# A change to a kernel

A Trainium2 kernel in raw Bass. Each change is traced through the code before it is run; then its result is given, and at the end why.

## The inputs

From the reference program:

~~~python
D_MODEL = 1024
BATCH = 1
SEQ = 256
DEPTH = 2
GRID_W = 64
CTX_LEN = 256
N_EVEN = (DEPTH + 1) // 2
N_ODD = DEPTH // 2
EPS = 1e-6
ROPE_HEAD_DIM = 64
ROPE_FREQS = ROPE_HEAD_DIM // 4
ROPE_BASE = 10000.0
SC_WIDTH = D_MODEL // 2
DA_HEADS = 4
DA_HEAD_DIM = ROPE_HEAD_DIM
DA_V_DIM = 2 * DA_HEAD_DIM
DA_QK_WIDTH = DA_HEADS * 2 * DA_HEAD_DIM
DA_WIDTH = DA_HEADS * DA_V_DIM
Q_BLOCK = 128
EVEN_SPLITS = (SC_WIDTH, 2 * SC_WIDTH, 3 * SC_WIDTH, 3 * SC_WIDTH + DA_QK_WIDTH, 3 * SC_WIDTH + 2 * DA_QK_WIDTH)
EVEN_IN = 3 * SC_WIDTH + 2 * DA_QK_WIDTH + DA_WIDTH
EVEN_OUT = SC_WIDTH + DA_WIDTH
POOL_WINDOWS = (2, 4, 8, 16)
POOL_RADII = tuple(w // 2 for w in POOL_WINDOWS)
POOL_GROUPS = 4
POOL_WIDTH = D_MODEL // 2
POOL_GROUP_DIM = POOL_WIDTH // POOL_GROUPS
RET_HEADS = 4
RET_QK_DIM = ROPE_HEAD_DIM
RET_V_DIM = 2 * RET_QK_DIM
RET_QK_WIDTH = RET_HEADS * RET_QK_DIM
RET_WIDTH = RET_HEADS * RET_V_DIM
RET_CHUNK = 128
ODD_OUT = POOL_WIDTH + RET_WIDTH
CHUNK = 64
def setup_inputs(seed=0):
    out = dict(first_inputs(seed))
    for name, value in second_inputs(seed + 1).items():
        if name != "x":
            out[name + "_2"] = value
    return out
def setup_inputs(seed=0):
    import zlib
    import numpy as np
    out = dict(_drawn_inputs(seed))
    spreads = {}
    factors = {'da_q_norm': 8.0,
     'da_k_norm': 8.0,
     'da_lq1': 8.0,
     'da_lk1': 8.0,
     'da_lq2': 8.0,
     'da_lk2': 8.0,
     'da_subln_g': 5.304,
     'pool_scale': 5.709,
     'ret_gn_g': 8.0,
     'ffn_conv_b': 8.0,
     'gdn_norm_w_2': 8.0,
     'hgrn_lb_logits_2': 8.0,
     'hgrn_norm_w_2': 8.0,
     'gla_w_gk2_2': 3.185,
     'gla_b_gk_2': 8.0,
     'gla_norm_w_2': 22.282}
    for name, (base, spread) in spreads.items():
        noise = np.random.default_rng([zlib.crc32(name.encode()), seed]).standard_normal(out[name].shape)
        drawn = base * np.exp(spread * noise) if base else spread * noise
        out[name] = __import__('jax').numpy.asarray(drawn.astype(out[name].dtype))
    for name, factor in factors.items():
        out[name] = (out[name] * factor).astype(out[name].dtype)
    return out
~~~

## The kernel

This version passes the check below. Parts that the changes do not touch are left out, as marked.

~~~python
import math
from contextlib import ExitStack, contextmanager
import numpy as np
import concourse.bass as bass
from concourse import mybir
from concourse.alu_op_type import AluOpType as ALU
F32 = mybir.dt.float32
F32R = mybir.dt.float32r
U32 = mybir.dt.uint32
ACT = mybir.ActivationFunctionType
AX_X = mybir.AxisListType.X
P = 128
D = 1024
KC = D // P
T = 256
TC = T // P
FF = 2816
FC = FF // P
# ... lines 19 to 22 left out
SLOTS = 4
AHEAD = SLOTS - 1
# ... lines 25 to 29 left out
HIDDEN_ORDER = list(range(3)) + [j for beside in HIDDEN_BESIDE for j in beside]
BANKS = 4
LEVELS = 7
SUB = 16
# ... lines 34 to 55 left out
    at, n = {}, 0
# ... lines 57 to 62 left out
        at[name] = n
# ... lines 64 to 68 left out
    def __init__(self, sem, ahead=0):
        self.sem, self.ahead, self.tally = sem, ahead, {}
# ... lines 71 to 73 left out
        base, local, reg, per = self._of(who)
        return base + local if reg is None else reg * per + (base + local)
    def inc(self, by=1):
        self._of("sent")[1] += by
        return self.sem, by
    def sent(self):
        return self.sem, self._value("sent") + self.ahead
    def due(self, who, n=1):
        self._of(who)[1] += n
        return self.sem, self._value(who) + self.ahead
    def free(self, who, n=1):
        self._of(who)[1] += n
        return self.sem, self._value(who)
# ... lines 87 to 89 left out
def repeat(eng, trips, *counts):
    with eng.Fori(0, trips) as i:
        for s, who, per in counts:
            t = s._of(who)
            t[0], t[1], t[2], t[3] = t[0] + t[1], 0, i, per
        yield i
    for s, who, per in counts:
        t = s._of(who)
        assert t[1] == per, (who, t, per)
        t[0], t[1], t[2] = t[0] + per * trips, 0, None
def build(nc, a, out, stop=None):
    with ExitStack() as ctx:
# ... lines 102 to 106 left out
        def signal(name, ahead=0):
# ... lines 108 to 115 left out
        X = sb("X", [P, KC, 2 * T])
        M = sb("M", [P, KC, T])
# ... lines 118 to 120 left out
        W = sb("W", [P, 8, 512])
        VC, NV = vector_columns()
        vec = sb("vec", [P, NV])
# ... lines 124 to 134 left out
        small = sb("small", [P, 160])
# ... lines 136 to 139 left out
        with nc.sbuf_tensor("Pj", [P, 24, 2 * T], F32) as Pj:
            pass
        Fs = sb("Fs", [P, 24, 2 * T], F32R)
# ... lines 143 to 148 left out
        P2 = Pj[:, :, :].rearrange("p c (a t) -> p (c a) t", a=2)
# ... lines 150 to 157 left out
        gb = psum("gb", [P, BANKS, 512])
        mb = psum("mb", [P, 4, 512])
# ... lines 160 to 181 left out
        gemm_out = signal("gemm_out")
        gemm_taken = signal("gemm_taken", BANKS)
# ... lines 184 to 279 left out
        gain_rows = signal("gain_rows")
        late_normed = signal("late_normed")
        mean_kept = signal("mean_kept")
        first_loaded = signal("first_loaded")
# ... lines 284 to 297 left out
        for name, n, kind in plan:
            if kind == "split":
                if not kinds or kinds[-1] == "raw":
                    runs.append(0)
# ... lines 302 to 311 stand in the diff
        OUT_ASIDE = {4: SLOTS + 3, 5: SLOTS + 4, 6: SLOTS, 7: SLOTS + 1}
        aside_of.update({first_of[f"{mixer}_out"] + t: w for mixer in ("od", "gdn0", "hgrn", "gla", "gdn1") if f"{mixer}_out" in first_of for t, w in OUT_ASIDE.items()})
        FIRST_ASIDE = SLOTS + 5
# ... lines 315 to 331 left out
        def _(sp):
# ... lines 333 to 343 left out
            for name, first, n, kind in [(name, *run, kind) for name, n, kind in plan for run in ORDER.get(name, ((0, n),))]:
                down = name.startswith("down")
                src = a[name]
                def load(chunk, part, slot, after):
                    if after is not None:
                        sp.wait_ge(after[0].sem, after[1])
                    blocks = PARTS[part] if down else KC
                    of = src[chunk] if isinstance(chunk, int) else src[bass.ds(chunk, 1)].rearrange("a p n -> p (a n)")
                    sp.dma_start(raw[:, slot, 0:blocks, :].rearrange("p k n -> p (k n)"),
                                 of[:, part * KC * P:(part * KC + blocks) * P]).then_inc(loaded[slot].sem, 16)
                def used(g):
                    if g < 0:
                        return None
                    return (gemm_out, g + 1) if kinds[g] == "raw" else (lo_ready, kinds[:g + 1].count("split"))
                if name == "down0":
                    for t in range(n):
                        by, count = used(start + t - SLOTS)
                        sp.wait_ge(by.sem, count)
                        if t < WIDE:
                            to, of = raw[:, t % SLOTS], src[:, :, t * P:(t + 1) * P].rearrange("m p n -> p m n")
                        else:
                            to = raw[:, t % SLOTS, 0:FC - WIDE, :].rearrange("p k n -> p (k n)")
                            of = src[t - WIDE, :, WIDE * P:FC * P]
# ... lines 367 to 389 stand in the diff
                for t in range(peel):
                    load(t // 3 if down else first + t, t % 3 if down else 0, t % SLOTS, used(start + t - SLOTS))
                with sp.Fori(0, (n - peel) // per) as i:
                    for u in range(per):
                        g, t = start + peel + u - SLOTS, peel + u
                        by, count = used(g)
                        load(i * 4 + t // 3 if down else i * per + (first + t), t % 3 if down else 0, u % SLOTS, (by, i * per + count))
                start += n
            if stop is None:
                for rows in (slice(0, 2), slice(2, 4), slice(4, 6), slice(6, 7), slice(7, 8)):
                    sp.wait_ge(*final_made.due("sp", rows.stop - rows.start))
                    sp.dma_start(out[:, rows, :], X[:, rows, 0:T]).then_inc(*stored.inc(16))
                sp.wait_ge(*stored.sent())
# ... lines 403 to 407 left out
        def pool_levels(pool):
            def step(ins):
                ins.then_inc(*pool_step.inc())
                pool.wait_ge(*pool_step.sent())
            same, upper, part = (X[:, r, T + P:2 * T] for r in range(3))
# ... lines 413 to 431 left out
        def _(pool):
# ... lines 433 to 442 left out
            def load(t, u):
                pool.dma_start(mod_ring[u], (a["mod_later"][t] if isinstance(t, int) else a["mod_later"][bass.ds(t, 1)].rearrange("a p n -> p (a n)"))).then_inc(mod_loaded[u].sem, 16)
# ... lines 445 to 457 left out
            pool.dma_start(M[:, :, :], a["pool_mat"]).then_inc(*later_consts.inc(16))
# ... lines 459 to 462 left out
        class Ahead:
            def __init__(self, n):
                self.n, self.runs, self.left, self.at = n, list(runs), 0, 0
            def begin(self):
# ... lines 467 to 472 stand in the diff
                    slot = slot, aside_of.get(self.at + self.n, slot)
# ... lines 474 to 476 left out
            def skip(self, n):
                self.at += n
                self.left -= n
        ahead = {"act": Ahead(SLOTS), "dve": Ahead(AHEAD)}
# ... lines 481 to 496 left out
        act_counts = ((hi_ready, "sent", BANKS), *((loaded[s], "act", 16) for s in range(SLOTS)), (gemm_out, "act", BANKS),
                      (gemm_taken, "act", BANKS))
        dve_counts = ((lo_ready, "sent", BANKS), (hi_ready, "dve", BANKS), (gemm_out, "dve", BANKS), (gemm_taken, "dve", BANKS))
        def act_tile(act, tiles=1, wait=False):
            for _ in range(tiles):
                here = gemm_out.due("act")
                if wait:
                    act.wait_ge(*here)
                split_hi(act, ahead["act"].next())
# ... lines 506 to 517 stand in the diff
            return nc.tensor.matmul(to, weight_block(w_slot, 1, k), x_hi, start=False, stop=stop)
        def rows_of(k, n):
            return Xs[:, k, 0:n], Xs[:, KC + k, 0:n]
        def pe_group(pe, first, n, ready, order=tuple(range(KC)), rows=rows_of):
            for u in range(first, first + AHEAD):
                pe.wait_ge(*lo_ready.due("pe"))
                pe.wait_ge(*gemm_taken.free("pe"))
            for k in order:
                ready(k)
                for u in range(first, first + AHEAD):
                    last = pe_block(gb[:, u % BANKS, 0:n], u % SLOTS, k, *rows(k, n), k == order[0], k == order[-1])
                    if k == order[-1]:
                        last.then_inc(*gemm_out.inc())
        SEQ = (slice(0, T), slice(T, 2 * T))
# ... lines 532 to 540 left out
        def pe_seq_group(pe, tiles, s, stats_at=None, last=()):
            for k in range(KC):
                pe.wait_ge(*h_ready.due("pe"))
                for u in tiles:
                    done = pe_block(gb[:, u, SEQ[s]], FIRST_ASIDE + u if u < AHEAD else u, k, Xs[:, k, SEQ[s]], Xs[:, KC + k, SEQ[s]], k == 0, k == KC - 1)
                    if k == KC - 1 and u in last:
                        done.then_inc(*gemm_out.inc())
                if k == stats_at:
                    pe_seq_stats(pe, 1)
        def pe_features(pe, tiles, n, ready=None, by_seq=False, gain=False):
            def tile(u):
                pe.wait_ge(*lo_ready.due("pe"))
                pe.wait_ge(*gemm_taken.free("pe"))
                for k in range(KC):
                    last = pe_block(gb[:, u % BANKS, 0:n], u % SLOTS, k, Xs[:, k, 0:n], Xs[:, KC + k, 0:n], k == 0, k == KC - 1)
                last.then_inc(*gemm_out.inc())
            peel = SLOTS if ready or by_seq or tiles == SLOTS else 0
            if gain:
                pe_gained(pe)
                pe_group(pe, 1, n, ready)
            elif ready:
                pe_group(pe, 0, n, ready)
            if by_seq:
                for u in range(AHEAD):
                    pe.wait_ge(*lo_ready.due("pe"))
                    pe.wait_ge(*gemm_taken.free("pe"))
                pe_seq_group(pe, range(AHEAD), 0, stats_at=1)
                pe_seq_group(pe, range(AHEAD), 1, last=range(AHEAD))
            for u in range(SLOTS if gain else AHEAD if ready or by_seq else 0, peel):
                tile(u)
            if tiles > peel:
                with repeat(pe, (tiles - peel) // SLOTS, (gemm_out, "sent", SLOTS), (gemm_taken, "pe", SLOTS), (lo_ready, "pe", SLOTS)):
                    for u in range(SLOTS):
                        tile(u)
        def pe_tokens(pe, tiles, n, halfway=None):
            with repeat(pe, tiles // SLOTS, (gemm_out, "sent", SLOTS), (gemm_taken, "pe", SLOTS), (lo_ready, "pe", SLOTS)):
                for u in range(0, SLOTS, 2):
# ... lines 578 to 581 left out
                    per = n // P // 2
# ... lines 583 to 609 left out
        def pe_out(pe, n, ready, layer_norm=False, warm=5, order=tuple(range(KC)), rows=rows_of, aside={}):
# ... lines 611 to 619 left out
        def pe_out_by_seq(pe, ready, order):
            pe_group(pe, 0, 2 * T, ready, order, lambda k, n: mix_split(k))
            for m in range(AHEAD, KC):
                pe.wait_ge(*lo_ready.due("pe"))
                pe.wait_ge(*gemm_taken.free("pe"))
# ... lines 625 to 628 left out
            for m in BY_SEQ:
                pe.wait_ge(*half_taken.due("pe"))
                for k in range(KC):
                    last = pe_block(gb[:, m % BANKS, SEQ[1]], m % SLOTS, k, mix_split(k)[0][:, SEQ[1]], mix_split(k)[1][:, SEQ[1]], k == 0, k == KC - 1)
                    if m == BY_SEQ[0] and k == 3:
                        pe_seq_stats(pe, 0)
                last.then_inc(*gemm_out.inc())
        def pe_ffn(pe, n, stats, layer_norm=False, warm=5, aside={}, gain=False):
            pe_features(pe, 2 * FC, n, pe_h(pe), gain=gain)
            for m in range(KC):
                pe.wait_ge(*gemm_taken.free("pe"))
                for part, blocks in enumerate(PARTS):
                    slot = aside.get(3 * m + part, (3 * m + part) % SLOTS)
                    pe.wait_ge(*lo_ready.due("pe"))
                    for b in range(blocks):
                        k = KC * part + b
                        if m == 0:
                            pe.wait_ge(*gemm_taken.seen("pe", 2 * FC + 1 - 2 * (k + 1)))
                        last = pe_block(gb[:, m % BANKS, 0:n], slot, b, hid[:, 0, k, :], hid[:, 1, k, :], k == 0, k == FC - 1)
                    last.then_inc(*gemm_out.inc())
            if stats:
                pe_stats(pe, stats, layer_norm)
                pe_warm(pe, warm)
        down_banks = [mb[:, 0, :], mb[:, 1, :], mb[:, 2, :], sbank[:, :]] + [gb[:, u, :] for u in range(BANKS)]
# ... lines 653 to 656 left out
        def pe_ffn0(pe):
            pe_features(pe, 2 * FC, 2 * T, by_seq=True)
            for k in range(WIDE):
                pe.wait_ge(*lo_ready.due("pe"))
                at = HIDDEN_ORDER.index(k)
                pe.wait_ge(*hidden_ready.due("pe", at - HIDDEN_ORDER.index(k - 1) if k else 1))
# ... lines 663 to 708 left out
        def use_table(name):
            if table["now"] != name:
# ... lines 711 to 723 stand in the diff
                    act_tile(act, tiles - 1 if last else tiles)
                act.wait_ge(*gemm_taken.due("act"))
# ... lines 726 to 731 stand in the diff
                    act_tile(act, 1)
            sq_added.due("act")
        def act_out(act, mixer=None):
# ... lines 735 to 737 left out
            for m in range(KC):
# ... lines 739 to 742 left out
                nc.scalar.activation(squares_at(m, T) if m else sq_sum(T), X[:, m, 0:T], ACT.Square, scale=1 / 32).then_inc(*sq_ready.inc())
# ... lines 744 to 748 left out
        def act_seq_norm(act, layer, norm, beside_row, between=None):
# ... lines 750 to 840 left out
        def dve_seq_norm(dve, part, layer, norm, mods_done, beside_row, beside=None, banks=None):
# ... lines 842 to 915 left out
            for k in range(KC):
                if k + 2 < KC:
                    scaled(k + 2, 1)
                low(k, 1)
        GN = T + 2
        def act_gained(act, which, i, m):
            if m == 0:
                at = VC[f"{which}_g"]
                both = vec[:, at:at + VC[f"{which}_b"] - at + 32].rearrange("p (a c) -> p c a", a=2)
                nc.scalar.activation(Pj[:, 0:KC, T:GN], both[:, KC * i:KC * i + KC, :], ACT.Identity)
            nc.scalar.activation(Pj[:, m, 0:T], X[:, m, 0:T], ACT.Identity, scale=ln_gain(which, i, m)[0]).then_inc(*gain_rows.inc())
        def pe_gained(pe):
            pe.wait_ge(*first_loaded.due("pe", 16))
            gemm_taken.free("pe")
            for k in range(KC):
# ... lines 931 to 945 stand in the diff
            return ready
        def link(dve, ins):
            ins.then_inc(*dve_step.inc())
            dve.wait_ge(*dve_step.sent())
# ... lines 950 to 952 left out
        def ln_gain(which, i, m):
            return vcol(f"{which}_g", KC * i + m), vcol(f"{which}_b", KC * i + m)
        def dve_ln(dve, which, i, split=True):
# ... lines 956 to 969 left out
            if split:
                gain, bias = ln_gain(which, i, 0)
# ... lines 972 to 986 left out
        def act_ln(act, which, i, split=True):
            act.wait_ge(*mean_done.due("act"))
            nc.scalar.activation(W[:, 2, 0:T], mb[:, 2, 0:T], ACT.Square, scale=1.0 / D).then_inc(*mean_squared.inc())
            act.wait_ge(*moments.due("act"))
            alink(act, nc.scalar.activation(W[:, 3, 0:T], W[:, 3, 0:T], ACT.Ln, bias=eps[:, 1:2]))
            nc.scalar.activation(W[:, 3, T:2 * T], W[:, 3, 0:T], ACT.Exp, scale=-0.5).then_inc(*rstd_ready.inc())
            for m in range(KC):
                act.wait_ge(*normed.due("act"))
                gain, bias = ln_gain(which, i, m)
                if split:
                    last = nc.scalar.activation(Xs[:, m, 0:T], work[:, m, :], ACT.Identity, bias=bias, scale=gain)
# ... lines 998 to 1004 stand in the diff
# ... lines 1005 to 1007 left out
            if layer_norm:
                if m > 1:
                    dve.wait_ge(*x_added.sent())
                nc.vector.tensor_tensor(x_sum, X[:, 0, 0:T] if m == 1 else x_sum, X[:, m, 0:T], ALU.add).then_inc(*x_added.inc())
# ... lines 1012 to 1020 left out
        def dve_out(dve, layer=None, mixer=None):
            dve_tile(dve, 4)
            for m in range(KC):
# ... lines 1024 to 1028 left out
                else:
                    nc.vector.scalar_tensor_tensor(out=X[:, m, 0:T], in0=gb[:, m % BANKS, 0:T], scalar=modv[:, layer, 2 * KC + m, 0:1],
                                                   in1=X[:, m, 0:T], op0=ALU.mult, op1=ALU.add).then_inc(*gemm_taken.inc())
                dve_sums(dve, m, T, layer is None)
                if 3 <= m < KC - 1:
                    dve_tile(dve)
# ... lines 1035 to 1041 stand in the diff
                if beside:
                    beside(m)
                dve.wait_ge(*gemm_out.due("dve", tiles))
                gemm_taken.due("dve")
                if layer is None:
                    last = nc.vector.scalar_tensor_tensor(out=X[:, m, 0:T], in0=X[:, m, 0:T], scalar=DN_ALPHA,
                                                          in1=gb[:, m % BANKS, 0:T], op0=ALU.mult, op1=ALU.add)
                else:
                    bank = banks[m] if banks else gb[:, m % BANKS, :]
                    for s in range(n // T):
                        cols = slice(s * T, (s + 1) * T)
                        last = nc.vector.scalar_tensor_tensor(out=X[:, m, cols], in0=bank[:, cols],
                                                              scalar=modv[:, layer, part * KC + m, s:s + 1],
                                                              in1=X[:, m, cols], op0=ALU.mult, op1=ALU.add)
                        if s + 1 < n // T:
                            last.then_inc(*dve_step.inc())
                last.then_inc(*gemm_taken.inc())
# ... lines 1059 to 1064 stand in the diff
                last = m == KC - 1
# ... lines 1066 to 1073 left out
                else:
                    dve_tile(dve)
                    dve.wait_ge(*row_hi.due("dve"))
                    nc.vector.tensor_tensor(Xs[:, KC + m, 0:T], X[:, m, 0:T], Xs[:, m, 0:T], ALU.subtract).then_inc(*h_ready.inc())
# ... lines 1078 to 1084 left out
        def dve_ffn(dve, layer, n, split=True, mods=None, gain=False):
# ... lines 1086 to 1137 left out
        def act_ffn(act, layer, n, split=True, gain=False):
            conv = layer is not None
            use_table(SILU)
            def pair(first=False):
                for u in range(2):
# ... lines 1143 to 1152 left out
                    src = W[:, 6 + u, 0:n] if conv else gb[:, 2 * u, 0:n]
                    nc.scalar.activation(W[:, 4 + u, 0:n], src, ACT.Silu).then_inc(*silu_done.inc())
# ... lines 1155 to 1162 left out
            if last:
# ... lines 1164 to 1178 stand in the diff
                for u in range(0, BANKS, 2):
                    act_tile(act, 2, wait=True)
                    gemm_taken.due("act", 2)
                    for b in range(2):
                        nc.scalar.activation(to(i * 2 + u // 2)[:, b * per:(b + 1) * per, :],
                                             gb[:, u + b, 0:per * T].rearrange("p (t n) -> p t n", n=T), ACT.Identity).then_inc(*gemm_taken.inc())
# ... lines 1185 to 1190 left out
        def gn_sums(pe, which, parts=1, banks=score_banks, start=True):
# ... lines 1192 to 1279 left out
        MOD_TURNS = (range(0, 4), range(4, 6), range(6, 7), range(7, 8))
# ... lines 1281 to 1752 left out
            def tile(u, n):
                pe.wait_ge(*lo_ready.due("pe"))
                pe.wait_ge(*gemm_taken.free("pe"))
                for k in range(KC):
                    last = pe_block(gb[:, u, 0:n], u, k, Xs[:, k, 0:n], Xs[:, KC + k, 0:n], k == 0, k == KC - 1)
                last.then_inc(*gemm_out.inc())
# ... lines 1759 to 1846 left out
        def act_odd_keep(act, t, to, func=ACT.Identity):
# ... lines 1848 to 1984 left out
        OUT_LATE = 28
# ... lines 1986 to 2006 left out
        late = [sbank[:, :], mb[:, 1, :], mb[:, 2, :], mb[:, 0, :]]
        aside = [sbank[:, :], mb[:, 2, :]]
# ... lines 2009 to 2022 left out
        def pe_gdn(pe, i, ready):
            chunk = lambda t: slice(t * P, (t + 1) * P)
            block_of = lambda bank, hh, t: bank[:, (2 * hh + t) * P:(2 * hh + t + 1) * P]
            def tile(n, between=None):
                pe.wait_ge(*lo_ready.due("pe"))
                pe.wait_ge(*gemm_taken.free("pe"))
                for k in range(KC):
                    last = pe_block(gb[:, n % BANKS, 0:T], n % SLOTS, k, Xs[:, k, 0:T], Xs[:, KC + k, 0:T], k == 0, k == KC - 1)
                    if k == KC - 1:
                        last.then_inc(*gemm_out.inc())
                    if between:
                        between(k)
# ... lines 2035 to 2102 left out
            def turn_values(p):
# ... lines 2104 to 2106 left out
                for hh in range(2):
# ... lines 2108 to 2116 stand in the diff
                            last = nc.tensor.matmul(mb[:, 2, 16 * t:16 * t + 16], X[:, k, chunk(t)], w_ba[:, i, k, :],
                                                    start=k == 0, stop=k == KC - 1)
# ... lines 2119 to 2257 left out
        def act_gdn(act, i):
# ... lines 2259 to 2304 left out
            def keep_cols(g):
                act.wait_ge(*rows_out.due("act", 17 if g == 0 else 1))
                nc.scalar.activation(X[:, :, T:2 * T].rearrange("p h (m c) -> p h m c", c=SUB)[:, :, :, 4 * g:4 * g + 4],
                                     late[g].rearrange("p (c h m) -> p h m c", c=4, h=HG), ACT.Identity).then_inc(*rows_act.inc())
            def keep_keys(p):
# ... lines 2310 to 2312 left out
                for hh in range(2):
                    h = 2 * p + hh
                    both = pair_of(aside[p % 2])[:, hh, :]
                    nc.scalar.activation(k_dec[:, h, :], both[:, 0:P], ACT.Identity, scale=e_last[:, h:h + 1])
# ... lines 2317 to 2327 stand in the diff
                    nc.scalar.activation(P2[:, 3 * HG + h, :], gb[:, n % BANKS, 0:T], ACT.Identity).then_inc(*gemm_taken.inc())
# ... lines 2329 to 2335 stand in the diff
                            keep_cols(g)
# ... lines 2337 to 2401 left out
            rows_dve.due("act", 16)
# ... lines 2403 to 2416 stand in the diff
                ba = mb[:, 2, 0:32].rearrange("p (a c) -> p a c", a=2)
# ... lines 2418 to 2493 left out
            def keep_rows(g):
                dve.wait_ge(*rows_out.due("dve"))
                nc.vector.tensor_copy(sub_rows[:, :, 4 * g:4 * g + 4], late[g].rearrange("p (i m) -> p m i", i=4)).then_inc(*rows_dve.inc())
            def decayed_queries():
# ... lines 2498 to 2506 stand in the diff
                if n == 4:
# ... lines 2508 to 2807 left out
        def dve_bounds(dve, m):
            if m == 1:
                col = lambda j: vcol("lb_logits", 8 * j, 8)
                top = small[:, 32:40]
                link(dve, nc.vector.tensor_tensor(top, col(0), col(1), ALU.max))
                for j in (2, 3):
                    link(dve, nc.vector.tensor_tensor(top, top, col(j), ALU.max))
                for j in range(4):
                    last = nc.vector.tensor_tensor(lb[j], col(j), top, ALU.subtract)
                last.then_inc(*dve_a.inc())
            if m == 3:
                dve.wait_ge(*act_a.due("dve"))
                link(dve, nc.vector.tensor_tensor(small[:, 40:48], lb[0], lb[1], ALU.add))
                for j in (2, 3):
                    link(dve, nc.vector.tensor_tensor(small[:, 40:48], small[:, 40:48], lb[j], ALU.add))
                link(dve, nc.vector.reciprocal(small[:, 40:48], small[:, 40:48]))
                link(dve, nc.vector.tensor_tensor(small[:, 48:56], lb[1], small[:, 40:48], ALU.mult))
                link(dve, nc.vector.tensor_scalar(small[:, 56:64], small[:, 48:56], -1.0, 1.0, ALU.mult, ALU.add))
                link(dve, nc.vector.tensor_scalar(small[:, 64:72], small[:, 56:64], -1.0, None, ALU.mult))
        def act_bounds(act, m):
            if m == 2:
                act.wait_ge(*dve_a.due("act"))
# ... lines 2830 to 2836 stand in the diff
            pe.wait_ge(*gate_log.due("pe"))
# ... lines 2838 to 2840 left out
            last.then_inc(*gate_turned.inc())
# ... lines 2842 to 2848 stand in the diff
            act_keep(act, 8, lambda i: P2[:, bass.ds(i, 1), :], lambda s: s[:, 0:T], ACT.Silu)
# ... lines 2850 to 2856 left out
                nc.scalar.activation(Xs[:, 2 * b:2 * b + 2, T:2 * T], score_banks[b].rearrange("p (a c) -> p a c", a=2), ACT.Identity).then_inc(*gate_hi.inc())
# ... lines 2858 to 2864 stand in the diff
                link(dve, nc.vector.tensor_scalar(k, k, 1.0, None, ALU.add))
# ... lines 2866 to 2888 left out
        gate_y = mb[:, 0:2, :]
# ... lines 2890 to 2896 stand in the diff
            pe_features(pe, 8, T)
# ... lines 2898 to 2901 left out
            pe_tokens(pe, 4, T)
# ... lines 2903 to 2909 stand in the diff
            act_keep(act, 8, lambda i: P2[:, bass.ds(i + 16, 1), :], lambda s: s[:, 0:T], ACT.Silu)
# ... lines 2911 to 2916 left out
            nc.scalar.activation(Xs[:, 0:4, T:2 * T], M[:, 0:4, :], ACT.Identity).then_inc(*gate_hi.inc())
            act_gla_core(act, z)
# ... lines 2919 to 2925 stand in the diff
            dve_pass(dve, 4)
# ... lines 2927 to 2930 left out
            nc.vector.tensor_tensor(Xs[:, KC:KC + 4, T:2 * T], M[:, 0:4, :], Xs[:, 0:4, T:2 * T], ALU.subtract).then_inc(*gate_lo.inc())
# ... lines 2932 to 2935 left out
        def _(pe):
# ... lines 2937 to 2946 left out
            for i, mixer in second:
# ... lines 2948 to 2954 stand in the diff
            if "ev_in" in names:
# ... lines 2956 to 2968 left out
            for i, mixer in second:
                if f"{mixer}_in" in names:
                    {"hgrn": act_hgrn, "gla": act_gla}.get(mixer, lambda e: act_gdn(e, i // 3))(act)
                    act_out(act, mixer=i)
# ... lines 2973 to 2979 stand in the diff
            dve.wait_ge(*vec_in.due("dve", 16))
# ... lines 2981 to 3001 left out
            for i, mixer in second:
                if f"{mixer}_in" in names:
# ... lines 3004 to 3006 left out
                    if i == 0:
# ... lines 3008 to 3014 stand in the diff
    halves = ((i[:, None] // 64) == (i[None, :] // 64)).astype(np.float32)
# ... lines 3016 to 3054 left out
    up = lambda w: f(w.reshape(KC, P, 2, FC, P).transpose(3, 2, 1, 0, 4).reshape(2 * FC, P, KC * P))
# ... lines 3056 to 3065 left out
    r["ev_in"] = tile(np.concatenate([w[:, 1536:3072], w[:, 512:1536], w[:, 0:512]], 1))
# ... lines 3067 to 3074 left out
    r["hgrn_in"], r["hgrn_out"] = tile(np.concatenate([w[:, 1024:2048], w[:, 0:1024], w[:, 2048:]], 1)), tile(v["hgrn_w_out_2"][0])
    w = v["gla_w_in_2"][0]
    r["gla_in"], r["gla_out"] = tile(w[:, :3072]), tile(v["gla_w_out_2"][0])
# ... lines 3078 to 3088 left out
    vec = {
        "c": np.stack([v["c"][0].reshape(KC, P), v["c_ctx"].reshape(KC, P)], 2).transpose(1, 0, 2).reshape(P, 16),
        "mod_b": col(v["mod_b"]), "norm1_g": col(v["norm1_g"]), "norm2_g": col(v["norm2_g"]), "sc_conv": taps(v["sc_conv_w"][0]),
        "q_norm": np.concatenate([v["da_q_norm"][0]] * 2)[:, None], "k_norm": np.concatenate([v["da_k_norm"][0]] * 2)[:, None],
        "lam": lam, "subln": col(v["da_subln_g"]), "pool_scale": col(v["pool_scale"]), "ret_gn": col(v["ret_gn_g"]),
        "decay": np.concatenate([rows(v["ret_decay_f"]), rows(v["ret_decay_b"])], 1),
# ... lines 3095 to 3100 left out
    at, n = vector_columns()
# ... lines 3102 to 3116 left out
~~~

## The check

Each version is built for the chip and then run in the instruction-level simulator with its race detector on. The run must end, and the outputs must be finite and agree with the reference within bounds. A version can fail by a data race, a semaphore race, a deadlock, NaN or inf, wrong values, a read of memory that it has not written, or a refusal by the build. The simulator fills memory that was never written with NaN and refuses most reads of bytes that still belong to an earlier tile. The race detector takes semaphore waits and drains, with what follows from them, as order. Queue order serves between TensorE's matmuls and transposes, except in the row-tile case below; on another engine it does not order a compute instruction's write after an earlier compute instruction's read, whatever the distance. It also counts as data races, when nothing orders them, two engines on one PSUM bank and 32-partition quadrant, reads included; two matmuls from different row tiles of one tiling mode into one bank and quadrant; and two Pool instructions in which different Q7 cores both read or both write the same 16 partitions, the cores being counted from each operand's start partition. A wait on an engine's compute instruction covers its earlier compute instructions. Most reads of SBUF or PSUM bytes last written under another tensor's name are refused, padding included.

## Change 1, to the kernel above

~~~diff
--- before.py
+++ after.py
@@ -302,10 +302,12 @@
                 runs[-1] += n
             kinds += [kind] * n
         first_of = {name: sum(p[1] for p in plan[:j]) for j, (name, _, _) in enumerate(plan)}
-        FIRST_LATE = [first_of[name] for name in (f"up_2_{i}" for i in range(4)) if name in first_of]
+        LATE_IN = ("hgrn_in", "gla_in", "gdn1_in")
+        FIRST_LATE = [first_of[name] for name in (*(f"up_2_{i}" for i in range(4)), *LATE_IN) if name in first_of]
         first_raw = Pj[:, 20:22, :].rearrange("p r (b n) -> p r b n", b=4)
         for g in FIRST_LATE:
             kinds[g] = "late"
+        kinds_in = {g: g in [first_of[name] for name in LATE_IN if name in first_of] for g in FIRST_LATE}
         aside_of = {}
         DOWN_ASIDE = {22: SLOTS, 23: SLOTS + 1}
         aside_of.update({first_of[f"down_2_{i}"] + t: w for i in range(4) if f"down_2_{i}" in first_of for t, w in DOWN_ASIDE.items()})
@@ -367,23 +369,25 @@
                         sp.dma_start(to, of).then_inc(loaded[t % SLOTS].sem, 16)
                     start += n
                     continue
-                if name in ("ev_in", "gdn0_in", "gdn1_in"):
+                if name in ("ev_in", "gdn0_in"):
                     for t in range(n):
                         load(even_chunk(t) if name == "ev_in" else gdn_chunk(t), 0, t % SLOTS, used(start + t - SLOTS))
                     start += n
                     continue
                 per = 12 if down else SLOTS
                 if start in FIRST_LATE:
-                    for t in (1, 2, 0, 3, 4, 5, 6, 7):
+                    chunk_of = gdn_chunk if name == "gdn1_in" else lambda t: first + t
+                    for t in (1, 2, 0, 3, *range(4, n if name == "gdn1_in" else 8)):
                         if t:
-                            load(first + t, 0, t % SLOTS, used(start + t - SLOTS))
+                            load(chunk_of(t), 0, t % SLOTS, used(start + t - SLOTS))
                         else:
                             sp.wait_ge(gemm_out.sem, start - KC + AHEAD)
-                            sp.dma_start(first_raw.rearrange("p r b n -> p (r b n)"), src[first]).then_inc(*first_loaded.inc(16))
-                    with sp.Fori(0, (n - 2 * per) // per) as i:
-                        for u in range(per):
-                            by, count = used(start + per + u)
-                            load(i * per + (first + 2 * per + u), 0, u, (by, i * per + count))
+                            sp.dma_start(first_raw.rearrange("p r b n -> p (r b n)"), src[chunk_of(0)]).then_inc(*first_loaded.inc(16))
+                    if name != "gdn1_in" and n > 2 * per:
+                        with sp.Fori(0, (n - 2 * per) // per) as i:
+                            for u in range(per):
+                                by, count = used(start + per + u)
+                                load(i * per + (first + 2 * per + u), 0, u, (by, i * per + count))
                     start += n
                     continue
                 peel = 0 if start >= SLOTS and kinds[start - 1] == kinds[start] else per
@@ -467,6 +471,9 @@
                 self.left, self.at = self.runs.pop(0), 0
             def next(self):
                 if self.at + self.n in FIRST_LATE:
+                    if self.n == SLOTS and kinds_in[self.at + self.n]:
+                        self.skip(1)
+                        return None
                     self.skip(1)
                 slot = (self.at + self.n) % SLOTS if self.left > self.n else None
                 if slot is not None:
@@ -506,12 +513,16 @@
         def dve_tile(dve, tiles=1):
             for _ in range(tiles):
                 split_lo(dve, ahead["dve"].next())
-        def dve_pass(dve, tiles):
-            with repeat(dve, tiles // SLOTS, *dve_counts):
+        def dve_pass(dve, tiles, late=False):
+            if late:
+                dve_tile(dve, SLOTS - 2)
+                gemm_out.due("dve", SLOTS - 1)
+                gemm_taken.due("dve", SLOTS)
+            with repeat(dve, tiles // SLOTS - late, *dve_counts):
                 dve_tile(dve, SLOTS)
                 gemm_out.due("dve", SLOTS)
                 gemm_taken.due("dve", SLOTS)
-            ahead["dve"].skip(tiles - SLOTS)
+            ahead["dve"].skip(tiles - SLOTS * (1 + late))
         def pe_block(to, w_slot, k, x_hi, x_lo, start, stop):
             nc.tensor.matmul(to, weight_block(w_slot, 0, k), x_hi, start=start, stop=False)
             nc.tensor.matmul(to, weight_block(w_slot, 0, k), x_lo, start=False, stop=False)
@@ -711,13 +722,13 @@
                 nc.scalar.preload_act_table_set(name)
                 table["now"] = name
         LN_EXP, SILU = "natural_log_exp_and_others", "silu_and_others"
-        def act_squares(act, n, tiles, beside=None):
+        def act_squares(act, n, tiles, beside=None, late=None):
             use_table(LN_EXP)
             for m in range(KC):
                 last = m == KC - 1
                 if last and tiles > 1:
                     act_tile(act)
-                    for _ in range(2):
+                    for _ in range(2 if late is None else 3):
                         split_hi(act, ahead["act"].next())
                     gemm_out.due("act", 2)
                 else:
@@ -726,6 +737,8 @@
                 if m > 2:
                     act.wait_ge(*sq_added.due("act"))
                 nc.scalar.activation(squares_at(m, n) if m else sq_sum(n), X[:, m, 0:n], ACT.Square, scale=1 / 32).then_inc(*sq_ready.inc())
+                if late is not None:
+                    act_gained(act, "ffn", late, m)
                 if beside:
                     beside(m)
                 if last and tiles == 1:
@@ -931,15 +944,20 @@
                 pe.wait_ge(*gain_rows.due("pe"))
                 last = nc.tensor.matmul(mb[:, 0, 0:GN], first_raw[:, k // 4, k % 4, :], Pj[:, k, 0:GN], start=k == 0, stop=k == KC - 1)
             last.then_inc(*gemm_out.inc())
-        def dve_late_norm(dve):
-            acc, mean, to = mb[:, 0, :], W[:, 2, T:2 * T], W[:, 6, 0:T]
+        late_row = W[:, 7, 0:T]
+        def dve_late_norm(dve, whole=False):
+            acc, mean, to = mb[:, 0, :], W[:, 2, T:2 * T], late_row if whole else W[:, 6, 0:T]
             dve.wait_ge(*gemm_out.due("dve"))
             nc.vector.tensor_scalar(small[:, 158:159], acc[:, T:T + 1], -1.0, None, ALU.mult).then_inc(*dve_step.inc())
             nc.vector.tensor_copy(small[:, 159:160], acc[:, T + 1:T + 2])
             dve.wait_ge(*dve_step.sent())
             dve.wait_ge(*mean_kept.due("dve"))
             link(dve, nc.vector.scalar_tensor_tensor(out=to, in0=mean, scalar=small[:, 158:159], in1=acc[:, 0:T], op0=ALU.mult, op1=ALU.add))
-            nc.vector.tensor_tensor(to, to, W[:, 3, T:2 * T], ALU.mult).then_inc(*late_normed.inc())
+            scaled = nc.vector.tensor_tensor(to, to, W[:, 3, T:2 * T], ALU.mult)
+            if whole:
+                link(dve, scaled)
+                scaled = nc.vector.tensor_scalar(to, to, small[:, 159:160], None, ALU.add)
+            scaled.then_inc(*late_normed.inc())
         def pe_h(pe):
             def ready(k):
                 pe.wait_ge(*h_ready.due("pe"))
@@ -998,7 +1016,7 @@
                 if m or not split:
                     last = nc.scalar.activation(X[:, m, 0:T], work[:, m, :], ACT.Identity, bias=bias, scale=gain)
                 last.then_inc(*(affine if split else final_made).inc())
-            if which == "mix":
+            if split:
                 nc.scalar.activation(W[:, 2, T:2 * T], mb[:, 2, 0:T], ACT.Identity, scale=1.0 / D).then_inc(*mean_kept.inc())
         def dve_sums(dve, m, n, layer_norm):
             sq_ready.due("dve")
@@ -1035,7 +1053,7 @@
             if mixer is not None:
                 nc.vector.memset(small[:, 158:159], 0.0).then_inc(*gemm_taken.inc())
                 dve_tile(dve)
-        def dve_residual(dve, layer, part, n, tiles, beside=None, stats=0, banks=None):
+        def dve_residual(dve, layer, part, n, tiles, beside=None, stats=0, banks=None, late=False):
             for m in range(KC):
                 held = stats and m == KC - 1
                 dve_tile(dve, (tiles if held else tiles - 1) if tiles > 1 else 0 if held else 1)
@@ -1059,6 +1077,9 @@
                 if stats:
                     dve_sums(dve, m, stats, layer is None)
                 if tiles > 1 and not held or tiles == 1 and held:
+                    dve_tile(dve)
+                if late and held:
+                    nc.vector.memset(small[:, 158:159], 0.0).then_inc(*gemm_taken.inc())
                     dve_tile(dve)
         def dve_down1(dve):
             for m in range(KC):
@@ -1164,15 +1185,26 @@
                 for k in range(EARLY):
                     act_hidden(act, k, BANKS)
                 pair()
-        def act_keep(act, chunks, to, src, func=ACT.Identity):
+        def act_late(act):
+            gemm_out.due("act")
+            gemm_taken.due("act")
+            act.wait_ge(*late_normed.due("act"))
+        def act_keep(act, chunks, to, src, func=ACT.Identity, late=False):
             if func == ACT.Silu:
                 use_table(SILU)
-            with repeat(act, chunks // BANKS, *act_counts, (gemm_taken, "sent", BANKS)) as i:
+            if late:
+                act_late(act)
+                nc.scalar.activation(to(0), src(late_row), func)
+                for u in range(1, BANKS):
+                    act_tile(act, 1, wait=True)
+                    gemm_taken.due("act")
+                    nc.scalar.activation(to(u), src(gb[:, u, :]), func).then_inc(*gemm_taken.inc())
+            with repeat(act, chunks // BANKS - late, *act_counts, (gemm_taken, "sent", BANKS)) as i:
                 for u in range(BANKS):
                     act_tile(act, 1, wait=True)
                     gemm_taken.due("act")
-                    nc.scalar.activation(to(i * BANKS + u), src(gb[:, u, :]), func).then_inc(*gemm_taken.inc())
-            ahead["act"].skip(chunks - BANKS)
+                    nc.scalar.activation(to(i * BANKS + (u + BANKS * late)), src(gb[:, u, :]), func).then_inc(*gemm_taken.inc())
+            ahead["act"].skip(chunks - BANKS * (1 + late))
         def act_keep_tokens(act, tiles, n, to):
             per = n // P // 2
             with repeat(act, tiles // BANKS, *act_counts, (gemm_taken, "sent", BANKS)) as i:
@@ -2108,9 +2140,12 @@
                     for t in range(TC):
                         last = nc.tensor.transpose(block_of(aside[p % 2], hh, t), P2[:, 2 * HG + 2 * p + hh, chunk(t)], ident[:, :])
                 last.then_inc(*v_turned.inc())
-            pe_group(pe, 0, T, ready)
+            if i:
+                pe_gained(pe)
+            pe_group(pe, i, T, ready)
             for n in range(AHEAD, len(GDN_TILES)):
-                tile(n)
+                if n >= AHEAD + i:
+                    tile(n)
                 if n == 3:
                     for t in range(TC):
                         for k in range(KC):
@@ -2317,11 +2352,15 @@
                     last = nc.scalar.activation(kb_g[:, h, :], both[:, P:T], ACT.Identity, scale=beta_g[:, h:h + 1])
                 last.then_inc(*rows_act.inc())
             for n, (kind, h) in enumerate(GDN_TILES):
-                if n < OUT_LATE:
-                    act_tile(act, 1, wait=True)
+                deferred = i and n == 0
+                if deferred:
+                    act_late(act)
                 else:
-                    act.wait_ge(*gemm_out.due("act"))
-                gemm_taken.due("act")
+                    if n < OUT_LATE:
+                        act_tile(act, 1, wait=True)
+                    else:
+                        act.wait_ge(*gemm_out.due("act"))
+                    gemm_taken.due("act")
                 if n and GDN_TILES[n - 1][0] != "z" and kind == "z":
                     silu(n - 1)
                 if kind == "z":
@@ -2329,7 +2368,7 @@
                 else:
                     c, m = conv_of(n)
                     act.wait_ge(*conv_kept.free("act"))
-                    nc.scalar.activation(W[:, 4 + m % 3, 0:T], gb[:, n % BANKS, 0:T], ACT.Identity,
+                    nc.scalar.activation(W[:, 4 + m % 3, 0:T], late_row if deferred else gb[:, n % BANKS, 0:T], ACT.Identity,
                                          scale=vcol("gdn_conv", 96 * i + 72 + c)).then_inc(*tap_done.inc())
                     if n == 31:
                         for g in range(4):
@@ -2403,14 +2442,18 @@
         def dve_gdn(dve, i):
             def conv(n):
                 c, m = conv_of(n)
-                a, t = gb[:, n % BANKS, 0:T], W[:, 4 + m % 3, 0:T]
+                deferred = i and n == 0
+                a, t = late_row if deferred else gb[:, n % BANKS, 0:T], W[:, 4 + m % 3, 0:T]
                 tap = [vcol("gdn_conv", 96 * i + 24 * k + c) for k in range(4)]
                 dve.wait_ge(*tap_done.due("dve"))
                 for k in (2, 1):
                     link(dve, nc.vector.scalar_tensor_tensor(out=t[:, 3 - k:T], in0=a[:, 0:T - 3 + k], scalar=tap[k], in1=t[:, 3 - k:T],
                                                              op0=ALU.mult, op1=ALU.add))
-                nc.vector.scalar_tensor_tensor(out=t[:, 3:T], in0=a[:, 0:T - 3], scalar=tap[0], in1=t[:, 3:T],
-                                               op0=ALU.mult, op1=ALU.add).then_inc(*gemm_taken.inc())
+                done = nc.vector.scalar_tensor_tensor(out=t[:, 3:T], in0=a[:, 0:T - 3], scalar=tap[0], in1=t[:, 3:T], op0=ALU.mult, op1=ALU.add)
+                if deferred:
+                    link(dve, done)
+                else:
+                    done.then_inc(*gemm_taken.inc())
                 nc.vector.memset(small[:, 150 + m % 3:151 + m % 3], 0.0).then_inc(*conv_done.inc())
             def softplus_arg():
                 dve.wait_ge(*pe_a.due("dve"))
@@ -2498,9 +2541,12 @@
                 dve.wait_ge(*conv_kept.due("dve", 16))
                 nc.vector.tensor_tensor(q_dec, q_dec, P2[:, 0:HG, P:T], ALU.mult).then_inc(*q_decayed.inc())
             for n, (kind, h) in enumerate(GDN_TILES):
-                if n <= OUT_LATE:
-                    dve_tile(dve)
-                gemm_out.due("dve")
+                if i and n == 0:
+                    dve_late_norm(dve, whole=True)
+                else:
+                    if n <= OUT_LATE and not (i and n == 1):
+                        dve_tile(dve)
+                    gemm_out.due("dve")
                 gemm_taken.due("dve")
                 if kind != "z":
                     conv(n)
@@ -2830,7 +2876,7 @@
                 nc.scalar.activation(small[:, 0:32], small[:, 0:32], ACT.Exp).then_inc(*act_a.inc())
         def pe_hgrn(pe, ready):
             z = hgrn_
-            pe_features(pe, 24, T, ready)
+            pe_features(pe, 24, T, ready, gain=True)
             pe_tokens(pe, 4, T)
             dve_a.due("pe")
             act_a.due("pe")
@@ -2842,7 +2888,9 @@
             pe_gla_core(pe, z)
         def act_hgrn(act):
             z = hgrn_
-            for c in range(KC):
+            act_late(act)
+            nc.scalar.activation(z.k[:, 0, :], late_row, ACT.Exp, scale=-1.0)
+            for c in range(1, KC):
                 act_tile(act, 1, wait=True)
                 gemm_taken.due("act")
                 nc.scalar.activation(z.k[:, c, :], gb[:, c % BANKS, 0:T], ACT.Exp, scale=-1.0).then_inc(*gemm_taken.inc())
@@ -2858,7 +2906,8 @@
             act_gla_core(act, z)
         def dve_hgrn(dve):
             z = hgrn_
-            dve_pass(dve, KC)
+            dve_late_norm(dve, whole=True)
+            dve_pass(dve, KC, late=True)
             dve.wait_ge(*gemm_taken.seen("dve"))
             def decay(h):
                 k = z.k[:, h, :]
@@ -2890,7 +2939,7 @@
         gate_log32 = M[:, 0:4, :].rearrange("p a c -> p (a c)").rearrange("p (t n) -> p t n", t=TC)
         def pe_gla(pe, ready):
             z = gla_
-            pe_features(pe, 8, T, ready)
+            pe_features(pe, 8, T, ready, gain=True)
             for k in range(KC):
                 last = nc.tensor.matmul(sbank[0:16, 0:T], w_gk[:, k, :], X[:, k, 0:T], start=k == 0, stop=k == KC - 1)
             last.then_inc(*low_rank.inc())
@@ -2903,7 +2952,7 @@
             pe_gla_core(pe, z)
         def act_gla(act):
             z = gla_
-            act_keep(act, 8, lambda i: P2[:, bass.ds(i, 1), :], lambda s: s[:, 0:T])
+            act_keep(act, 8, lambda i: P2[:, bass.ds(i, 1), :], lambda s: s[:, 0:T], late=True)
             act.wait_ge(*low_ones.due("act"))
             act.wait_ge(*low_rank.due("act"))
             nc.scalar.activation(gk_T[0:16, :], sbank[0:16, 0:T], ACT.Identity).then_inc(*low_kept.inc())
@@ -2919,7 +2968,8 @@
         def dve_gla(dve):
             z = gla_
             nc.vector.memset(gk_T, 1.0).then_inc(*low_ones.inc())
-            dve_pass(dve, 16)
+            dve_late_norm(dve, whole=True)
+            dve_pass(dve, 16, late=True)
             dve.wait_ge(*low_out.due("dve"))
             link(dve, nc.vector.tensor_scalar(gate_log32, gate_y, -1.0, None, ALU.mult))
             nc.vector.tensor_tensor(gate_log32, gate_log32, gate_y, ALU.min).then_inc(*gate_ready.inc())
@@ -2948,7 +2998,7 @@
                 if f"{mixer}_in" in names:
                     {"hgrn": pe_hgrn, "gla": pe_gla}.get(mixer, lambda e, r: pe_gdn(e, i // 3, r))(pe, pe_h(pe))
                 if f"up_2_{i}" in names:
-                    pe_ffn(pe, T, T, layer_norm=True, warm=4 if i < 3 else 0, aside=DOWN_ASIDE, gain=True)
+                    pe_ffn(pe, T, T, layer_norm=True, warm=0, aside=DOWN_ASIDE, gain=True)
         @block.scalar
         def _(act):
             act_first(act)
@@ -2973,7 +3023,7 @@
                     act_ln(act, "mix", i)
                 if f"up_2_{i}" in names:
                     act_ffn(act, None, T, gain=True)
-                    act_squares(act, T, 3, beside=(lambda m: act_bounds(act, m)) if i == 0 else None)
+                    act_squares(act, T, 3, beside=(lambda m: act_bounds(act, m)) if i == 0 else None, late=i if i < 3 else None)
                     act_ln(act, "ffn", i, i < 3)
         @block.vector
         def _(dve):
@@ -3008,7 +3058,7 @@
                         nc.vector.memset(small[:, 157:158], 0.0).then_inc(*inv_free.inc())
                 if f"up_2_{i}" in names:
                     dve_ffn(dve, None, T, gain=True)
-                    dve_residual(dve, None, 0, T, 3, stats=T, beside=(lambda m: dve_bounds(dve, m)) if i == 0 else None)
+                    dve_residual(dve, None, 0, T, 3, stats=T, beside=(lambda m: dve_bounds(dve, m)) if i == 0 else None, late=i < 3)
                     dve_ln(dve, "ffn", i, i < 3)
 def shape_tables():
     i = np.arange(P)
~~~

### Trace

1. Inventory, in diff order.
- Plan: `hgrn_in`, `gla_in` and `gdn1_in` join `FIRST_LATE`; their first chunk becomes kind "late".
- `sp`: chunk 0 goes to `first_raw` (`Pj[:, 20:22, :]`); the others go to `raw` slots, in order 1, 2, 0, 3, and so on.
- `Ahead.next`: the act side returns `None` for a late input tile.
- `dve_pass`: gains a late peel of one group.
- `act_squares`: a third split at the last m, and `act_gained(act, "ffn", late, m)` for each m, writing `Pj[:, m, 0:T]` and, at m = 0, `Pj[:, 0:KC, T:GN]`.
- `dve_late_norm`: `late_row = W[:, 7, 0:T]`, plus an added bias operation.
- `act_ln`: `mean_kept` is issued for every split norm.
- `dve_residual`: an extra memset incrementing `gemm_taken`, and one more tile.
- `act_late`, `act_keep`, `pe_gdn`, `act_gdn`, `dve_gdn`, hgrn and gla: output tile 0 comes from `mb[:, 0, 0:GN]` by way of `late_row`.
- Calls: `warm=0`, and `late=` for i < 3.

2. Does the late norm compute the right value? `pe_gained` accumulates `first_raw` against `Pj[:, k, 0:GN]`, 258 columns: scaled X, then gain, then bias. With G the gain sum, `dve_late_norm` forms (acc − mean·G)·rstd. With `whole` it adds `small[:, 159:160]`, the bias sum. `link` waits between the last two writes. The added operand is a `[P, 1]` fp32 SBUF scalar, which VectorE takes. The arithmetic closes.

3. Is `mean_kept` balanced? It was sent only for "mix", and is now sent for every split norm. The ffn norm at i = 3 has `split` false, so it sends none. The ffn norms at i = 0, 1 and 2 are each followed by one late mixer, and each calls `dve_late_norm` once. It balances if all stages are present.

4. Can `late_row` be overwritten while in use? In the gdn path conv rows are `W[:, 4 + m % 3]`, so 4, 5 and 6. The printed SiLU target is `W[:, 4 + u]`, and `6 + u` is read only with `conv`, which is false for layer `None`. Both readers wait: act on `late_normed`, and dve's conv by way of `tap_done`. No printed line touches row 7 in between.

5. Are the group counts consistent? For gla, `pe_features(pe, 8, T, ready, gain=True)` has `tiles > SLOTS`. `pe_gained` makes tile 0, `pe_group(pe, 1, ...)` makes 1, 2 and 3, and the range from 4 to peel 4 is empty. One loop trip makes 4 to 7. Act does late tile 0, peeled 1 to 3, then `8 // 4 - 1` = 1 trip with destinations 4 to 7. Dve does a peel of 2 tiles, then for 16 tiles 3 trips, and skips 16 − 8 = 8. For hgrn, `dve_pass(dve, 8, late=True)` has 1 trip and skips 0. In gdn1, tile 3 is already in the group, so `n >= AHEAD + i` skips `tile(3)` and starts at 4. These match.

6. Is bank 0's release of `gemm_taken` made up? Output tile 0 no longer sits in `gb`, so nobody drains it. The memset in `dve_residual` at m = 7 increments `gemm_taken` once after that residual. `pe_gained` calls `gemm_taken.free("pe")` with no wait, which only advances the count. The same scheme is used by `dve_out` with `mixer`. It closes.

7. What occupies `Pj` when the new `act_gained` writes it? In `pe_ffn`, each output m runs all parts, reading `hid[:, 0, k, :]` and `hid[:, 1, k, :]` for k = 0 to 21. So hid is live until m = 7, k = 21. Its size is 2 × 22 × 256 × 4 = 45056 bytes per partition. `Fs` is `[P, 24, 2 * T]` float32r, 49152 bytes, and is allocated right after the scoped `Pj` of the same size is released, so it takes the same bytes. The line defining `hid` is left out. Twenty-two rows of `[hi T | lo T]` fit `Fs` exactly in this indexing.

8. Could hid lie elsewhere? Named allocations are X 16 KiB, M 8, W 16 and Pj/Fs 48. `Xs`, indexed to 2·KC rows of 2T, is 32, and `raw` with four slots of 8·128 fp32 is 16. Four hi/lo weight slots of 8 KiB are 32. That is 168 KiB, before the aside slots, `vec`, `modv`, `mod_ring`, `w_ba` and `w_gk`. The Trainium skill's SBUF page gives about 208 KiB usable. A separate 44 KiB hid would bring the sum to 212 KiB, so hid sharing Fs is what the sizes point to. Of 24 rows hid needs 22, so any contiguous placement meets rows 2 to 7.

9. Run the new write at i = 0. At m = 0 PE finishes parts 0 to 2, dve makes X[:, 0] and increments `gemm_taken`. Act waits for that, squares it, then `act_gained` writes `Pj[:, 0:8, 256:258]` and `Pj[:, 0, 0:256]`. PE meanwhile goes on to m = 1, with banks m % 4 to spare, and reads `hid[:, 0, 0, :]` and `hid[:, 1, 0, :]`, and later every k up to 7. Does anything make act wait for PE's m = 7? The waits of this loop, among them `gemm_taken.due("act")` for the current m and `sq_added`, reach no output past m. Outputs m + 1 to 7 are not covered. At m = 3 the write to `Pj[:, 3, 0:T]` meets reads from m = 4 to 7; only at m = 7 has PE finished.

10. Compare the old caller. The mixer's out projection reads mix operands through `rows`, `Xs` by default, so writing Pj there need not meet hid. In the new caller the projection reads hid itself, a different situation.

11. Check the DMA to `first_raw`. `sp.wait_ge(gemm_out.sem, start - KC + AHEAD)` is `start - 5`. Down tiles increment `gemm_out` per part, 24 in all, so 5 parts remain: m = 6 parts 1 and 2, and m = 7 parts 0 to 2. Part 2 covers k = 16 to 21. If hid starts at row 0, rows 20 and 21 are still being read while the DMA writes them. The old margin of KC single-tile outputs does not cover this either.

12. Weighing. Counts, the late arithmetic and `late_row` close on printed lines. What stays open is Pj being written by ScalarE and by the DMA while TensorE still reads hid over the same bytes, with no wait on the last down output. The detector should report that as unordered access, on every schedule; the stale-name read or wrong sums would come behind it. The reservation is that hid's own definition is left out, so its place rests on sizes and indexing. The forecast is a data race between `act_gained` and the down matmuls.

Verdict before the run: it fails with a data race (chance of passing: 30 in 100).

### Result

The version failed with a data race.

~~~text
RaceCondition: Single-core race (core 0)
WRITE(Pj) without proper synchronization with prior op READ(Fs) which is PE instruction #7906, but this WRITE is only synchronized with PE instructions through #7900.
Prior Instruction I-8092 :  PE Matmult out=[dt.float32@gb_set+512:[[2048, 128], [1, 256]]] in=[dt.float32r@Fs_set+256:[[12288, 128], [1, 256]], dt.float32r@w_lo_set+3200:[[4096, 128], [1, 128]]] start_tensor_calc=False stop_tensor_calc=False tile_size=(128, 128) tile_position=(0, 0) 
Current Instruction I-16713 : ACT Activation out=[dt.float32@Pj_set+256:[[12288, 128], [512, 8], [1, 2]]] in=[dt.float32@vec_set+677:[[741, 128], [1, 8], [32, 2]], 0, 1, 0] func=ActivationFunctionType.Identity 
~~~

## Trying a fix

Steps 9 and 11 found it. ACT writes `Pj[:, 0:8, 256:258]` synchronized only through PE #7900, while #7906 reads `Fs` at 256 into bank 1 for m = 1. The repair makes both `act_gained` and the `first_raw` DMA follow the last down matmul, without holding back weights needed sooner.

~~~diff
--- before.py
+++ after.py
@@ -378,9 +378,10 @@
                 if start in FIRST_LATE:
                     chunk_of = gdn_chunk if name == "gdn1_in" else lambda t: first + t
-                    for t in (1, 2, 0, 3, *range(4, n if name == "gdn1_in" else 8)):
+                    for t in (*((1, 2, 3, 4, 0) if kinds_in[start] else (1, 2, 0, 3, 4)), *range(5, n if name == "gdn1_in" else 8)):
                         if t:
                             load(chunk_of(t), 0, t % SLOTS, used(start + t - SLOTS))
                         else:
-                            sp.wait_ge(gemm_out.sem, start - KC + AHEAD)
+                            gained = gain_rows.due("sp", KC)
+                            sp.wait_ge(*(gained if kinds_in[start] else (gemm_out.sem, start - KC + AHEAD)))
                             sp.dma_start(first_raw.rearrange("p r b n -> p (r b n)"), src[chunk_of(0)]).then_inc(*first_loaded.inc(16))
                     if name != "gdn1_in" and n > 2 * per:
@@ -738,6 +739,7 @@
                     act.wait_ge(*sq_added.due("act"))
                 nc.scalar.activation(squares_at(m, n) if m else sq_sum(n), X[:, m, 0:n], ACT.Square, scale=1 / 32).then_inc(*sq_ready.inc())
-                if late is not None:
-                    act_gained(act, "ffn", late, m)
+                if late is not None and last:
+                    for row in range(KC):
+                        act_gained(act, "ffn", late, row)
                 if beside:
                     beside(m)
~~~

ACT gains all eight rows after the m = 7 `gemm_taken` wait, which follows the last down output; the DMA waits for those eight `gain_rows` increments. ACT likely needs chunks 1 to 4 before gaining, so they precede chunk 0 on the `sp` queue, avoiding a deadlock. Up groups advance the same count by eight without waiting on it. The main risk is a left-out mixer access to `Pj`, W row 7 or `mb` bank 0 that the first race hid. Chance of passing: 66 in 100.

The patched version failed with a data race.

~~~text
PsumBankConflict: PSUM bank conflict (core 0): PE WRITE(mb) and the earlier Activation READ(mb) both use PSUM bank 6, partitions 0-31, and nothing orders them: the earlier instruction is Activation instruction #1476 and engine PE is only synchronized with Activation instructions through #1475. Two engines may not access one 2048-byte PSUM bank within the same 32-partition quadrant at the same time, reads included and whether or not their bytes overlap (here partitions 0-127 on Activation and 0-127 on PE): the bank is one single-ported RAM per partition and the hardware does not arbitrate. On trn2 the NEFF runs to completion and NRT reports TRAINIUM_NC_ERROR_TYPE_PSUM_COLLISION (NRT_EXEC_COMPLETED_WITH_ERR, code 1004), a colliding read can return corrupted data and a colliding Activation or DVE write is mostly dropped; measured for every pairing of a PE write, an Activation read or write and a DVE read or write in one block, clean across quadrants and across banks. Order the two with a semaphore wait, or put them on different banks. (neuron-cc's scheduler fences such pairs, in a pass 
~~~

### A second try, on top of the first

The `Pj` over `Fs` race is no longer reported; the run stops at another fault. PE writes `mb` bank 6 while Activation #1476 has read it, and PE is synchronized only through #1475. With `gb` likely in banks 0 to 3, bank 6 is `mb[:, 2]`. The change's `if split:` makes `act_ln` end every split ffn norm by reading that bank, after the last `affine`. `h_ready` therefore covers only the earlier activations. In gdn1 tile 3 belongs to `pe_group(pe, 1, ...)`, so the `mb[:, 2, 16 * t...]` matmuls at n = 3 follow with no wait on that read; DVE alone waits for `mean_kept`. That this is the reported write is likely. This repair gives PE the read's completion. Waiting after each gained group keeps `pe_gained` early and also covers hgrn, gla and up.

~~~diff
--- before.py
+++ after.py
@@ -571,4 +571,5 @@
                 pe_gained(pe)
                 pe_group(pe, 1, n, ready)
+                pe.wait_ge(*mean_kept.due("pe"))
             elif ready:
                 pe_group(pe, 0, n, ready)
@@ -2146,4 +2147,6 @@
                 pe_gained(pe)
             pe_group(pe, i, T, ready)
+            if i:
+                pe.wait_ge(*mean_kept.due("pe"))
             for n in range(AHEAD, len(GDN_TILES)):
                 if n >= AHEAD + i:
~~~

Each split norm sends one `mean_kept` and is followed by one gained group, so the PE count stays equal to the sent count, also across the up groups. The read needs nothing from PE after `pe_gained`, so the wait adds no cycle. PE then holds the completion of the `mb[:, 2]` read before any later `mb` write. What remains is a conflict in a left-out mixer line, or in the gdn1 start, which the earlier faults may have hidden. Chance of passing: 73 in 100.

The patched version passed the check.

The pass bears out both orderings: `act_gained` after the last down output, and PE's wait on `mean_kept`. The patched version was not run on a chip. It cures both races and gives up gaining rows beside the down outputs. No run tested alone the `first_raw` wait, the chunk order, guessed from left-out lines, or the wait in `pe_features`, which may be more order than up, hgrn and gla need. The second message named no mixer; gdn1 stays likely.

## Why change 1 failed

The check takes a write over bytes that another engine reads as ordered only by a semaphore wait or a drain, or by what follows from them, and it must cover that read. Before the change the rows were likely gained beside the mixer's out projection; that call is left out. The projection's operands come through `rows`, by default `Xs`, so hid was not being read there.

The second fault falls under the check's PSUM rule: two engines on one bank and 32-partition quadrant need an order, reads included and whatever the columns. Before the change the ffn norm had no `mean_kept` read. ACT's printed read of `mb[:, 2, 0:T]` stood at the start of `act_ln`, ahead of the activations that lead to `h_ready`, and PE's waits on `h_ready` protected gdn1's matmuls.

A chip could be harmed: per the Trainium skill's overview, engines are ordered only by semaphores and unsynced access is a real hazard. TensorE could multiply overwritten hidden values. For the bank, the Trainium skill's PSUM page says that the hardware does not arbitrate, and that a colliding read can return wrong data.

The trace in hindsight. The forecast was right; step 9 decided it. Step 7 is false in "rows of [hi T | lo T]": the first message's read of `Fs` at 256 with weight block 1 is the hi part of k = 1, so the hi blocks of k = 0 and 1 are contiguous. Step 9 stops short with "every k up to 7": each output reads k up to 21. Steps 7 and 8 inferred from sizes that hid shares these bytes; the message settles it. Step 11's overlap is likely, and no run tested it alone; the patched version makes that DMA wait for the eight `gain_rows` increments. Step 3 balanced `mean_kept` but missed that PE has no printed wait on ACT's added read of `mb[:, 2]` before gdn1's `w_ba` matmuls. The second run showed a race on such a read, and the patched version passed with that wait.

To carry over. When a helper is called from an earlier phase, list what lives under every other name on the bytes it writes, and find an order, by waits or drains and what follows from them, that covers the last access on another engine, not only the current iteration. Do the same for PSUM banks that a moved or added read holds longer.
